# A change to a kernel

A Trainium2 kernel in raw Bass. Each change is traced through the code before it is run; then its result is given, and at the end why.

## The inputs

From the reference program:

~~~python
D_MODEL = 1024
BATCH = 1
SEQ = 256
DEPTH = 1
HEAD_DIM = 64
ATT_WIDTH = D_MODEL // 2
RWKV_WIDTH = D_MODEL - ATT_WIDTH
ATT_HEADS = ATT_WIDTH // HEAD_DIM
RWKV_HEADS = RWKV_WIDTH // HEAD_DIM
MIX_WIDTH = ATT_WIDTH + RWKV_WIDTH
DILATED_PATTERNS = ((128, 1), (512, 4), (2048, 16))
DECAY_LORA = 64
AAA_LORA = 64
GATE_LORA = 128
SHIFT_WIDTH = 3 * RWKV_WIDTH + DECAY_LORA + AAA_LORA + GATE_LORA
IN_WIDTH = 3 * ATT_WIDTH + SHIFT_WIDTH
PEER_N_KEYS = 128
PEER_N_EXPERTS = PEER_N_KEYS * PEER_N_KEYS
PEER_HEADS = 8
PEER_KEY_DIM = 256
PEER_TOPK = 16
PEER_TOKEN_BLOCK = 128
NORM_EPS = 1e-6
LNX_EPS = 64e-5
MASK_VALUE = -1e30
DEPTH_2 = 2
ROPE_THETA = 10000.0
GM_HEADS = D_MODEL // 2 // HEAD_DIM
GM_CHUNK = 128
NSA_HEADS = D_MODEL // 2 // HEAD_DIM
NSA_KV = NSA_HEADS // 4
NSA_HPG = NSA_HEADS // NSA_KV
CMP_LEN = 32
CMP_STRIDE = 16
SEL_BLOCK = 64
SEL_TOPN = 8
WINDOW = 512
Q_BLOCK = 128
POOL_WIDTH = D_MODEL // 2
POOL_WINDOWS = (2, 4, 8, 16)
S5_GROUP_CH = 16
def setup_inputs(seed=0):
    out = dict(first_inputs(seed))
    for name, value in second_inputs(seed + 1).items():
        if name != "x":
            out[name + "_2"] = value
    return out
def setup_inputs(seed=0):
    import zlib
    import numpy as np
    out = dict(_drawn_inputs(seed))
    spreads = {}
    factors = {'norm1_g': 2.911,
     'q_norm_g': 8.0,
     'k_norm_g': 8.0,
     'w_decay_up': 5.082,
     'k_k': 3.239,
     'lnx_g': 5.521,
     'lnx_b': 31.437,
     'norm2_g': 7.29}
    for name, (base, spread) in spreads.items():
        noise = np.random.default_rng([zlib.crc32(name.encode()), seed]).standard_normal(out[name].shape)
        drawn = base * np.exp(spread * noise) if base else spread * noise
        out[name] = __import__('jax').numpy.asarray(drawn.astype(out[name].dtype))
    for name, factor in factors.items():
        out[name] = (out[name] * factor).astype(out[name].dtype)
    return out
~~~

## The kernel

This version passes the check below. Parts that the changes do not touch are left out, as marked.

~~~python
from contextlib import ExitStack, contextmanager
import numpy as np
import concourse.bass as bass
from concourse import mybir
F32 = mybir.dt.float32
F32R = mybir.dt.float32r
U32 = mybir.dt.uint32
ACT = mybir.ActivationFunctionType
ALU = mybir.AluOpType
AXX = mybir.AxisListType.X
P = 128
S = 256
# ... lines 13 to 43 left out
MATS = ["ones", "ident", "blockones", "rotate"]
# ... lines 45 to 52 left out
def constant_matrices():
# ... lines 54 to 57 left out
    out[MAT["ones"]] = 1
# ... lines 59 to 76 left out
        after = (j > i) if d == 0 else (j < i)
# ... lines 78 to 92 left out
def over_tiles(eng, first, count, body):
    turns = count // RING if count >= 2 * RING else 0
# ... lines 95 to 98 left out
    for i in range(turns * RING, count):
        body(i, (first + i) % RING, (first + i) // RING)
def build(nc, A):
    with ExitStack() as ctx:
        def sb(name, shape, dt=F32, where=ctx):
            return where.enter_context(nc.sbuf_tensor(name, shape, dt))
        def sem(name):
            return ctx.enter_context(nc.semaphore(name))
# ... lines 107 to 116 left out
        mats = sb("mats", [P, len(MATS), P])
        mod = sb("mod", [P, 48])
        gs = sb("gs", [P, 2, KT])
        ps = ctx.enter_context(nc.psum_tensor("ps", [P, 8, 512], F32))
        loaded = [sem(f"tile_loaded{i}") for i in range(RING)]
        high_done = sem("high_done")
        tiles_freed = sem("tiles_freed")
        tiles_used = sem("tiles_used")
        table_in = sem("table_in")
        stored = sem("stored")
        tables = counter()
        sets = [[sem(f"stage{j}_{i}") for i in range(44)] for j in range(2)]
# ... lines 129 to 134 left out
        def mat(name):
            return mats[:, MAT[name], :]
        @contextmanager
        def stage():
            mine, other = sets[stages[0] % 2], sets[1 - stages[0] % 2]
            again = stages[0] > 0
            stages[0] += 1
            with nc.Block() as block:
                if again:
                    @block.gpsimd
                    def _(pool):
                        pool.sem_clear(range(other[0].num, other[0].num + len(other)))
                yield block, mine
        def take(count):
            stream[0] += count
            return stream[0] - count
        def refill(sp, first, count):
            def load(i, slot, turn):
                sp.wait_ge(tiles_freed, i + (first + 1))
                sp.dma_start(ring[:, slot, :], A["stream"][bass.ds(i + (first + RING), 1)]
                             .rearrange("a p n -> (a p) n")).then_inc(loaded[slot], 16)
            over_tiles(sp, first, min(count, TOTAL - RING - first), load)
        def split_no(tile):
            return tile - T_ADA
        def high(act, tile, turns=0):
            n = split_no(tile)
            act.wait_ge(loaded[tile % RING], turns * 16 + 16 * (tile // RING + 1))
            if n >= PAIRS:
                act.wait_ge(tiles_used, turns * RING + (n - PAIRS + 1))
            nc.scalar.activation(wh[:, n % PAIRS, :], ring[:, tile % RING, :], ACT.Copy).then_inc(high_done, 1)
        def low(dve, tile, turns=0):
            n = split_no(tile)
            dve.wait_ge(high_done, turns * RING + (n + 1))
            nc.vector.tensor_tensor(wl[:, n % PAIRS, :], ring[:, tile % RING, :],
                                    wh[:, n % PAIRS, :].bitcast(F32), ALU.subtract).then_inc(tiles_freed, 1)
        def product(out, tile, k, source, start, stop, turns=0, token_major=False, src=None):
            n = split_no(tile) % PAIRS
            cols = slice(k * S, (k + 1) * S) if token_major else slice(k * P, (k + 1) * P)
            w = wh[:, n, cols], wl[:, n, cols]
            for p, (a, b) in enumerate(((0, 0), (0, 1), (1, 0))):
                left, right = (source[b], w[a]) if token_major else (w[a], source[b])
                last = nc.tensor.matmul(out, left, right, start=(start and p == 0), stop=(stop and p == 2),
                                        skip_group_check=True)
            return last
        def product_both(out, tile, k, source, start, stop):
            n = split_no(tile) % PAIRS
            cols = slice(k * P, (k + 1) * P)
            nc.tensor.matmul(out, wh[:, n, cols], source.rearrange("p a t -> p (a t)"), start=start, stop=stop,
                             skip_group_check=True)
            return nc.tensor.matmul(out[:, 0:S], wl[:, n, cols], source[:, 0, :], start=False, stop=stop,
                                    skip_group_check=True)
        def split_high(act, src, gain, done):
            for k in range(KT):
                nc.scalar.activation(srch[:, k, :], src[:, k, :], ACT.Copy, scale=gain(k) if gain else 1.0
                                     ).then_inc(done, 1)
        def split_low(dve, src, gain, high_part, done):
            for k in range(KT):
# ... lines 192 to 197 stand in the diff
                def _(act):
                    for k in range(KT):
                        nc.scalar.activation(sq[:, k, :], xT[:, k, :], ACT.Square).then_inc(squared, 1)
                    act.wait_ge(scaled, 1)
                    nc.scalar.activation(rstd[:, :], rstd[:, :], ACT.Sqrt).then_inc(root, 1)
                @block.tensor
                def _(pe):
                    for k in range(KT):
                        pe.wait_ge(squared, k + 1)
                        last = nc.tensor.matmul(ps[:, 0, 0:S], mat("ones"), sq[:, k, :], start=(k == 0),
                                                stop=(k == KT - 1))
                    last.then_inc(summed, 1)
                @block.vector
                def _(dve):
                    n = counter()
                    dve.wait_ge(summed, 1)
                    nc.vector.tensor_scalar(rstd[:, :], ps[:, 0, 0:S], 1.0 / D, NORM_EPS, ALU.mult,
                                            ALU.add).then_inc(scaled, 1)
                    dve.wait_ge(root, 1)
                    nc.vector.reciprocal(rstd[:, :], rstd[:, :]).then_inc(v, 1)
                    dve.wait_ge(v, n())
                    for k in range(KT):
                        nc.vector.scalar_tensor_tensor(hT[:, k, :], xT[:, k, :], gain(k), rstd[:, :], ALU.mult,
                                                       ALU.mult).then_inc(v, n.one())
                    if shift:
                        for k in range(KT):
                            dve.wait_ge(v, k + 2)
                            nc.vector.tensor_scalar(hT[:, k, :], hT[:, k, :], shift(k), None, ALU.add)
        def mean_square(pe, squared, summed, bank=7):
            for k in range(KT):
                pe.wait_ge(squared, k + 1)
                last = nc.tensor.matmul(ps[:, bank, 0:S], mat("ones"), sq[:, k, :], start=(k == 0), stop=(k == KT - 1))
            last.then_inc(summed, 1)
        def sum_squares(pe, squared, begin, end):
            for k in range(begin, end):
                if squared:
                    pe.wait_ge(squared, k + 1)
                last = nc.tensor.matmul(ps[:, 7, 0:S], mat("ones"), sq[:, k, :], start=(k == 0), stop=(k == KT - 1),
                                        skip_group_check=True)
            return last
        def take_rstd(dve, summed, scaled, root, inverted, bank=7):
            dve.wait_ge(summed, 1)
            nc.vector.tensor_scalar(rstd[:, :], ps[:, bank, 0:S], 1.0 / D, NORM_EPS, ALU.mult, ALU.add
# ... lines 241 to 245 left out
        mats_in = sem("mats_in")
        with ExitStack() as tmp, stage() as (block, (c_ready, columns, v, squared, summed, scaled, root, inverted, vecs_in,
# ... lines 248 to 251 left out
            def _(sp):
                for i in range(RING):
                    sp.dma_start(ring[:, i, :], A["stream"][i]).then_inc(loaded[i], 16)
                refill(sp, first, 2)
                sp.dma_start(xT[:, :, :], A["xT"]).then_inc(x_in, 16)
                refill(sp, first + 2, T_ADA - 2)
            @block.scalar
            def _(act):
                act.dma_start(vecs[:, :], A["vecs"]).then_inc(vecs_in, 16)
# ... lines 261 to 296 left out
            def _(pe):
                def column(u):
                    pe.wait_ge(tiles_freed, KT * (u + 1))
                    for j in range(KT):
                        last = nc.tensor.matmul(ps[:, 0, u * KT + j:u * KT + j + 1], acc[:, u, j * P:(j + 1) * P],
                                                mat("ones")[:, 0:1], start=True, stop=True)
# ... lines 303 to 308 left out
            def _(pool):
                nc.gpsimd.memset(mat("ones"), 1.0).then_inc(ones_in, 1)
        late_in = [sem(f"late_in{i}") for i in range(LATE_RING)]
        late_used = sem("late_used")
        def late_load(sp, i):
            if i >= LATE_RING:
                sp.wait_ge(late_used, i - LATE_RING + 1)
            sp.dma_start(late_slot(i), A["ada_late"][i]).then_inc(late_in[i % LATE_RING], 16)
# ... lines 317 to 329 left out
        def late_column(pe):
            pe.wait_ge(late_used, KT)
            for j in range(KT):
                last = nc.tensor.matmul(ps[:, 7, j:j + 1], late_sum[:, j * P:(j + 1) * P], mat("ones")[:, 0:1],
# ... lines 334 to 336 left out
        def late_rows(pe, pair, bank):
            for n in range(2):
                i = 2 * pair + n
                pe.wait_ge(late_in[i % LATE_RING], 16 * (i // LATE_RING + 1))
                for half in range(2):
                    at = (2 * n + half) * QUARTER
                    last = nc.tensor.matmul(ps[at:at + QUARTER, bank, :], c_wide[:, i % KT, :],
# ... lines 344 to 346 left out
        def late_turn(u, rows):
            for c in range(4):
                at = 8 * u + 2 * c
                last = nc.tensor.matmul(ps[:, 7, at:at + 2], rows[:, c * P:(c + 1) * P],
                                        mat("pick")[:, 2 * QUARTER:2 * QUARTER + 2], start=True, stop=True)
# ... lines 352 to 357 left out
        def project(count, src, evacuate, tok_count=0, tok_evacuate=None, gain=None, copies=False, norm=None, keep=False,
                    stats=False, sums_only=False, late_count=0, loads=None, last_loads=None, pe_first=None):
            with ExitStack() as tmp, stage() as (block, (bank_free, src_high, src_low, squared, summed, scaled, root,
                                                         inverted, low_copied, normed, shifting, written, *_)):
                first = take(tok_count + count)
                low_part = sb(f"low_part{first}", [P, 2, S], where=tmp)
                whole = None if copies else sb(f"whole{first}", [P, 2, S], where=tmp)
                total = tok_count + count
                splits = min(total, TOTAL - AHEAD - first)
                def bank(i):
# ... lines 368 to 382 left out
                def _(act):
                    if norm:
                        for k in range(KT):
                            act.wait_ge(normed, k + 1)
                            if keep:
                                nc.scalar.activation(srch[:, k, :], src[:, k, :], ACT.Copy).then_inc(src_high, 1)
                            else:
                                nc.scalar.activation(srch[:, k, :], src[:, k, :], ACT.Identity, bias=norm[1](k)
# ... lines 391 to 402 left out
                        act.wait_ge(written, k + 1)
                        nc.scalar.activation(sq[:, k, :], xT[:, k, :], ACT.Square).then_inc(squared, 1)
                    def copy_low(i, turns=0):
                        act.wait_ge(tiles_used, turns * RING + (split_no(first + i) + 1))
                        b = bank(i) % 2
                        nc.scalar.activation(low_part[:, b, :], ps[:, b, S:2 * S], ACT.Copy).then_inc(low_copied, 1)
                    for i in range(tok_count):
                        high(act, first + AHEAD + i)
                    begin = tok_count
                    if not tok_count:
                        copy_low(0)
                        begin = 1
                    turns = 0 if late_count else (splits - begin) // RING
                    if turns >= 2:
                        with act.Fori(0, turns) as g:
                            for u in range(RING):
                                high(act, first + AHEAD + begin + u, g)
                                copy_low(begin + u, g)
                    else:
                        turns = 0
                    for i in range(begin + turns * RING, total):
                        if i < splits:
                            high(act, first + AHEAD + i)
                        copy_low(i)
                        if stats and i >= 2:
                            square(i - 2)
                    if stats:
                        square(count - 2)
                        square(count - 1)
                        if not sums_only:
                            act.wait_ge(scaled, 1)
                            nc.scalar.activation(rstd[:, :], rstd[:, :], ACT.Sqrt).then_inc(root, 1)
                @block.tensor
# ... lines 436 to 441 stand in the diff
                            pe.wait_ge(bank_free, i // 2 + 1)
                        for k in range(KT // 2):
                            src_k = i % 2 * (KT // 2) + k
                            if i < 2:
                                pe.wait_ge(src_low, src_k + 1)
                            for t in range(TT):
                                begins, ends = i % 2 == 0 and k == 0, i % 2 == 1 and k == KT // 2 - 1
                                cols = slice(t * P, (t + 1) * P)
                                last = product(ps[:, i // 2 % 2, t * S:(t + 1) * S], first + i, k,
                                               (srch[:, src_k, cols], srcl[:, src_k, cols]), begins and t == 0, ends,
                                               token_major=True)
                        last.then_inc(tiles_used, 1)
                    def tile(i, turns=0):
                        b = bank(i)
                        pe.wait_ge(tiles_freed, turns * RING + (first + i + 1))
                        pe.wait_ge(bank_free, turns * RING + (b + 1))
                        for k in range(KT):
                            if i == 0:
                                pe.wait_ge(src_low, k + 1)
                            last = product_both(ps[:, b % 2, :], first + i, k, srcs[:, k], k == 0, k == KT - 1)
                        last.then_inc(tiles_used, 1)
                    begin = tok_count
                    if gain:
                        tile(0)
                        mean_square(pe, squared, summed)
                        begin = 1
                    turns = (total - begin) // RING
                    if turns >= 2:
                        with pe.Fori(0, turns) as g:
                            for u in range(RING):
                                tile(begin + u, g)
                    else:
                        turns = 0
# ... lines 475 to 481 left out
                def _(dve):
                    dve.sem_inc(bank_free, 2)
                    if norm:
                        def low_of(k):
                            dve.wait_ge(src_high, k + 1)
                            if keep:
                                nc.vector.tensor_tensor(srcl[:, k, :], src[:, k, :], srch[:, k, :].bitcast(F32),
                                                        ALU.subtract).then_inc(src_low, 1)
                            else:
                                nc.vector.scalar_tensor_tensor(srcl[:, k, :], src[:, k, :], norm[1](k),
                                                               srch[:, k, :].bitcast(F32), ALU.add, ALU.subtract
                                                               ).then_inc(src_low, 1)
                        for k in range(KT + 2):
                            if k < KT:
                                nc.vector.scalar_tensor_tensor(src[:, k, :], xT[:, k, :], norm[0](k), rstd[:, :],
                                                               ALU.mult, ALU.mult
                                                               ).then_inc(shifting if keep and norm[1] else normed, 1)
                                if keep and norm[1]:
                                    dve.wait_ge(shifting, k + 1)
                                    nc.vector.tensor_scalar(src[:, k, :], src[:, k, :], norm[1](k), None, ALU.add
# ... lines 502 to 510 left out
                    def out(i, turns=0, at=None):
                        b, which = bank(i), (i if at is None else at) - tok_count
# ... lines 513 to 550 left out
        def swiglu(gain, aside=None, stats=False):
            with ExitStack() as tmp, stage() as (block, (src_high, src_low, squared, summed, scaled, root, inverted,
# ... lines 553 to 720 left out
        def attention(pairs, out, tag, late_of=None):
# ... lines 722 to 736 left out
            with ExitStack() as tmp, stage() as (block, (scored, shifted, maxed, exped, probs_ready, turned, turned_back,
# ... lines 738 to 752 left out
                def _(pe):
# ... lines 754 to 762 left out
                    def turn(p):
                        u = pairs[p]
                        pe.wait_ge(probs_ready, p + 1)
                        for x in range(2):
                            if p:
                                pe.wait_ge(turned_back, 2 * p - 1 + x)
                            for kt, tokens, n, at in blocks(u)[0]:
                                for m, t in enumerate(tokens):
# ... lines 771 to 773 left out
                                    if n == P:
                                        last = nc.tensor.transpose(dst, src, mat("ident"))
                                    else:
                                        last = nc.tensor.matmul(dst, src, mat("ident"), start=True, stop=True)
# ... lines 778 to 869 left out
                                nc.scalar.activation(own, own, ACT.Exp, bias=stat[:, p, 0, x, t:t + 1],
                                                     accum_out=stat[:, p, 1, x, t:t + 1]).then_inc(exped, 1)
                    def copy_turned(p):
                        if p >= 2:
                            act.wait_ge(mixed, p - 1)
                        found, W = blocks(pairs[p])
                        for x in range(2):
                            act.wait_ge(turned, 2 * p + 1 + x)
                            n = max(b[2] for b in found)
                            nc.scalar.activation(pT[0:n, p % 2, x, 0:W], ps[0:n, 4 + x, 0:W], ACT.Copy
                                                 ).then_inc(turned_back, 1)
                    def copy_out(group):
                        act.wait_ge(mixed, ends[group] + 1)
                        nc.scalar.activation(out[:, pairs[ends[group]]["j"], :], ps[:, 6 + group % 2, 0:S], ACT.Copy
                                             ).then_inc(out_copied, 1)
                    for step in range(NP + 4):
                        if step < NP:
                            exp(step)
                        if 2 <= step <= NP + 1:
                            copy_turned(step - 2)
                        if step >= 4 and step - 4 in ends:
                            copy_out(ends.index(step - 4))
        mixer = ExitStack()
        zT = sb("zT", [P, T_IN, S], where=mixer)
        vtok = sb("vtok", [P, TT, 512], where=mixer)
        wkv = ExitStack()
        alpha, beta, kappa, rho = (sb(n, [P, 2, 4, S], where=wkv) for n in ("alpha", "beta", "kappa", "rho"))
        gT = sb("gT", [P, 4, S], where=wkv)
        bonus = sb("bonus", [P, 4, S], where=wkv)
        ysum = sb("ysum", [P, 2, 512], where=wkv)
        carry = sb("carry", [P, 2, 4], where=wkv)
        LATE_W_IN, LATE_PREP = KT, 3 * KT
        def late_slot(i):
# ... lines 903 to 912 stand in the diff
        def copy_in(i, high_part, low_part):
            return nc.vector.tensor_tensor(one(zT, i), high_part, low_part, ALU.add)
        project(T_IN, hT, copy_in, T_IN_TOK,
                lambda i, src: nc.vector.tensor_copy(vtok[:, :, i * S:(i + 1) * S], src), copies=True,
                norm=(lambda k: gs[:, 0, k:k + 1], lambda k: mod[:, k:k + 1]), late_count=LATE_W_IN,
                last_loads=load_bias)
        with ExitStack() as tmp, stage() as (block, (squared, summed, scaled, root, inverted, spread, c0_ready, c_ready,
                                                     weighted, before_in, both_in, late_summed, late_copied,
                                                     late_turned, *_)):
            root_qk = gT[:, 0, :]
            c0 = sb("c0", [P, 14], where=tmp)
            shift_rest = sb("shift_rest", [P, 6, S], where=tmp)
            qk = zT[:, 0:8, :].rearrange("p a t -> p (a t)")
            zr = zT[:, 8:22, :]
            EARLY_SHIFTS = 6
            def shifted(i):
                return rho[:, i // 4, i % 4, :] if i < 8 else shift_rest[:, i - 8, :]
            @block.sync
            def _(sp):
                for i in range(LATE_W_IN + LATE_RING, LATE_PREP):
                    late_load(sp, i)
                sp.wait_ge(table_in, 16 * NH)
            @block.scalar
            def _(act):
                def weigh(i):
                    nc.scalar.activation(shifted(i), zr[:, i, :], ACT.Copy, scale=c0[:, i:i + 1]
                                         ).then_inc(weighted, 1)
                nc.scalar.activation(sq[:, :, :].rearrange("p a t -> p (a t)"), qk, ACT.Square).then_inc(squared, 1)
                act.wait_ge(c0_ready, 2)
                for i in range(EARLY_SHIFTS):
                    weigh(i)
                act.wait_ge(scaled, 1)
                nc.scalar.activation(root_qk, root_qk, ACT.Sqrt).then_inc(root, 1)
# ... lines 946 to 951 left out
            def _(pe):
                pe.wait_ge(mats_in, 16)
                pe.wait_ge(squared, 1)
                for pair in range(2):
                    for q in range(4):
                        last = nc.tensor.matmul(ps[quarter_rows(q), 0, 0:S],
                                                mat("pick")[:, pair * QUARTER:(pair + 1) * QUARTER],
# ... lines 959 to 964 left out
                for pair in range(2):
                    for q in range(4):
                        last = nc.tensor.matmul(ps[:, 1 + q, pair * S:(pair + 1) * S],
                                                mat(f"spread{pair}")[quarter_rows(q), :], root_qk[quarter_rows(q), :],
# ... lines 969 to 996 left out
                for i in range(EARLY_SHIFTS - 2):
                    shift(i)
                dve.wait_ge(summed, 1)
                nc.vector.tensor_scalar(root_qk, ps[:, 0, 0:S], 1.0 / HD, NORM_EPS, ALU.mult, ALU.add).then_inc(scaled, 1)
                for i in range(EARLY_SHIFTS - 2, EARLY_SHIFTS + 1):
                    shift(i)
                dve.wait_ge(root, 1)
                nc.vector.reciprocal(root_qk, root_qk).then_inc(inverted, 1)
                for i in range(EARLY_SHIFTS + 1, 14 + 2):
                    shift(i)
                dve.wait_ge(spread, 1)
                for b, name in enumerate(("q_norm_g", "k_norm_g")):
                    cols = slice(1024 * b, 1024 * b + 1024)
                    nc.vector.scalar_tensor_tensor(qk[:, cols], qk[:, cols], vec(name),
                                                   ps[:, 1 + 2 * b:3 + 2 * b, :].rearrange("p b n -> p (b n)"),
                                                   ALU.mult, ALU.mult)
                dve.wait_ge(late_summed, 1)
                dve.wait_ge(late_turned, 1)
                nc.vector.tensor_tensor(mod[:, 16:24], ps[:, 7, 0:KT], vec_all("ada_b")[:, 16:24], ALU.add)
                late_mod(1)
                late_mod(2)
            @block.gpsimd
            def _(pool):
                for i in range(14):
                    pool.wait_ge(both_in, i + 1)
                    nc.gpsimd.tensor_copy(zr[:, i, :], shifted(i))
        def head(tensor, i):
            return [tensor[x * HD:(x + 1) * HD, i, :] for x in range(2)]
        attention([dict(j=j, q=head(zT, j), k=head(zT, 4 + j), w=(S, S),
                        bias=bias[:, 2 * j:2 * j + 2, :, :].rearrange("p x t k -> p x (t k)"),
                        v=[[vtok[:, t, h * HD:(h + 1) * HD] for t in range(TT)] for h in (2 * j, 2 * j + 1)])
                   for j in range(4)], mix, "dilated", range(LATE_PREP, LATE_PREP + LATE_RING))
        attn.close()
# ... lines 1030 to 1047 stand in the diff
            def _(act):
                nc.scalar.activation(zT[0:64, 20, :], zT[0:64, 20, :], ACT.Tanh).then_inc(squashed, 1)
                nc.scalar.activation(zT[:, 21, :], zT[:, 21, :], ACT.Sigmoid).then_inc(squashed, 1)
                for d in range(2):
                    act.wait_ge(raised, 8 * d + 8)
                    for j in range(4):
                        bank, col = 4 * d + j // 2, j % 2 * S
                        nc.scalar.activation(logw[:, d, j, :], ps[:, bank, col:col + S], ACT.Sigmoid,
                                             bias=vec("w_decay0", 4 * d + j)).then_inc(sig_done, 1)
                        nc.scalar.activation(aa[:, d, j, :], ps[:, bank + 2, col:col + S], ACT.Sigmoid,
# ... lines 1058 to 1065 stand in the diff
                        nc.tensor.matmul(ps[:, bank, col:col + S], lora[0:64, d, j * P:(j + 1) * P], zT[0:64, 20, :],
                                         start=True, stop=True).then_inc(raised, 1)
                        nc.tensor.matmul(ps[:, bank + 2, col:col + S], lora[64:128, d, j * P:(j + 1) * P],
                                         zT[64:128, 20, :], start=True, stop=True).then_inc(raised, 1)
# ... lines 1070 to 1075 stand in the diff
                    nc.vector.tensor_scalar(kk[:, j, :], kT[:, j, :], vec("k_k", j), None, ALU.mult).then_inc(v, 1)
                nc.vector.tensor_scalar(omka[:, :], vec_all("k_a"), -1.0, 1.0, ALU.mult, ALU.add)
                dve.wait_ge(v, 4)
                nc.vector.tensor_tensor(sq[:, 0:4, :], kk[:, :, :], kk[:, :, :], ALU.mult)
                nc.vector.tensor_scalar(half_rk[:, :], vec_all("r_k"), 0.5, None, ALU.mult)
        with ExitStack() as tmp, stage() as (block, (summed, gated, kk_ready, exp_in, exps, v, kb_ready, bonus_sum, g_done,
                                                     kk_root, kk_inverted, spread, kd_in, carry_in, late_copied,
                                                     late_turned, mod_in, *_)):
            DECAY = float(np.exp(-0.5))
            cum = zT[:, 0:8, :].rearrange("p (d a) t -> p d a t", d=2)
            inv2 = hT[:, :, :].rearrange("p (d a) t -> p d a t", d=2)
            kk_root_at = sq[:, 0, :]
            kd = [vtok[:, :, :].rearrange("p a (b t) -> p (a b) t", t=S), sq[:, 4:8, :]]
            bonus_k = sq[:, 0:4, :]
            def spread_out(j):
                return ps[:, 4 + j if j < 3 else 1, 0:S]
            off = logw[:, :, :, :]
            mid = sb("mid", [P, 2, 8], where=tmp)
            @block.tensor
            def _(pe):
                for j in range(4):
                    last = nc.tensor.matmul(ps[quarter_rows(j), 1, 0:S], mat("pick")[:, 0:QUARTER], sq[:, j, :],
                                            start=True, stop=True)
                last.then_inc(summed, 1)
                for j in range(4):
                    nc.tensor.matmul(ps[:, 2 + j // 2, j % 2 * S:j % 2 * S + S], g_up[:, j * P:(j + 1) * P],
                                     zT[:, 21, :], start=True, stop=True).then_inc(gated, 1)
                pe.wait_ge(kk_inverted, 1)
                for j in range(4):
                    last = nc.tensor.matmul(spread_out(j), mat("spread0")[quarter_rows(j), :],
                                            kk_root_at[quarter_rows(j), :], start=True, stop=True)
                last.then_inc(spread, 1)
                pe.wait_ge(late_copied, 1)
                late_turn(3, ysum[:, 0, :]).then_inc(late_turned, 1)
                pe.wait_ge(kb_ready, 4)
                for b in range(2):
                    nc.tensor.matmul(ps[:, 4 + b, :], mat("blockones"), bonus_k[:, 2 * b:2 * b + 2, :].rearrange(flat),
# ... lines 1113 to 1135 left out
            def _(dve):
# ... lines 1137 to 1139 left out
                for d in range(2):
                    for j in range(4):
                        for c in range(2):
                            cols = slice(c * P, c * P + P)
                            nc.vector.tensor_tensor_scan(cum[:, d, j, cols], mat("ones"), logw[:, d, j, cols], 0.0,
# ... lines 1145 to 1187 left out
                for b in range(2):
                    nc.vector.tensor_tensor(bonus[:, 2 * b:2 * b + 2, :].rearrange(flat), ps[:, 4 + b, :],
                                            vT[:, 2 * b:2 * b + 2, :].rearrange(flat), ALU.mult)
        feat.close()
# ... lines 1192 to 1194 left out
        with stage() as (block, (turned, *_)):
# ... lines 1196 to 1198 left out
            def _(pe):
                for n, (_, src, c) in enumerate(jobs):
                    for j in range(4):
                        last = nc.tensor.transpose(ps[:, n, j * P:(j + 1) * P], src[:, j, c * P:(c + 1) * P],
                                                   mat("ident"))
# ... lines 1204 to 1228 left out
        def half_mat(name, d, part=slice(0, P)):
            return mats[part, MAT[name], d * HALF:(d + 1) * HALF]
# ... lines 1231 to 1238 left out
        for first_chunk in (True, False):
            chunk = [0, 1] if first_chunk else [1, 0]
            cols = [slice(c * P, c * P + P) for c in chunk]
            with stage() as (block, (lt_done, x0_done, extra_done, w, *each)):
# ... lines 1243 to 1251 left out
                def _(pe):
                    def blocks_of(d, bank, left, right, counted):
                        for at in range(NH):
                            for b in range(2):
                                r = half_rows(b)
                                last = nc.tensor.matmul(ps[r, bank, at * HALF:(at + 1) * HALF], left[r, at, :],
# ... lines 1258 to 1271 left out
                    def with_state(d, bank, left, matrix, ends):
                        for h in range(NH):
                            at = place_of(h)
                            dst = ps[:, bank, at * HD:(at + 1) * HD]
# ... lines 1276 to 1400 left out
                def _(dve):
                    def mask_extra(lv, q):
                        dst, mask = ((MT, "strict"), (N1, "upto"), (N2, "upto"))[lv]
                        dve.wait_ge(extra_done, 2 * lv + q + 1)
                        for d in range(2):
                            at = 4 * (q ^ d)
                            nc.vector.tensor_tensor(dst[d][:, at:at + 4, :],
                                                    ps[:, G_BANK[d], :].rearrange("p (h t) -> p h t", t=P),
                                                    every_head(mat(f"{mask}{d}"), 4), ALU.mult).then_inc(masked[d], 1)
# ... lines 1410 to 1430 left out
                    for lv in range(len(LEVELS)):
                        if lv < 3:
                            mask_extra(lv, 0)
                        for d in range(2):
                            for matrix, bank, done, ready in ((X, 1, x_done, x_ready), (XT, 2, xt_done, xt_ready)):
# ... lines 1436 to 1439 left out
                                nc.vector.tensor_tensor(matrix[d][:, :, :], matrix[d][:, :, :], bank_heads(d, bank),
# ... lines 1441 to 1466 left out
        with ExitStack() as tmp, stage() as (block, (v, centred, squared, root, normed, turned, root_in, *_)):
            st = sb("st", [P, 2, 16], where=tmp)
            y = ysum[:, :, :].rearrange("p c (h e) -> p (c h) e", e=HD)
            ysq = sq[:, 0:4, :].rearrange("p a t -> p (a t)").rearrange("p (h e) -> p h e", e=HD)
            @block.scalar
            def _(act):
                act.wait_ge(centred, 1)
                nc.scalar.activation(ysq, y, ACT.Square).then_inc(squared, 1)
                act.wait_ge(root_in, 1)
                nc.scalar.activation(st[:, 1, :], st[:, 1, :], ACT.Sqrt).then_inc(root, 1)
            @block.vector
            def _(dve):
                n = counter()
                nc.vector.tensor_reduce(st[:, 0, :], y, AXX, ALU.add).then_inc(v, n.one())
                dve.wait_ge(v, n.now)
                nc.vector.tensor_scalar(st[:, 0, :], st[:, 0, :], 1.0 / HD, None, ALU.mult).then_inc(v, n.one())
                dve.wait_ge(v, n.now)
                nc.vector.tensor_tensor(y, y, st[:, 0, :].unsqueeze(2).broadcast_to([P, 16, HD]),
                                        ALU.subtract).then_inc(centred, 1)
                dve.wait_ge(squared, 1)
                nc.vector.tensor_reduce(st[:, 1, :], ysq, AXX, ALU.add).then_inc(v, n.one())
                dve.wait_ge(v, n.now)
                nc.vector.tensor_scalar(st[:, 1, :], st[:, 1, :], 1.0 / HD, 64e-5, ALU.mult,
                                        ALU.add).then_inc(root_in, 1)
                dve.wait_ge(root, 1)
                nc.vector.reciprocal(st[:, 1, :], st[:, 1, :]).then_inc(v, n.one())
                dve.wait_ge(v, n.now)
                nc.vector.tensor_tensor(y, y, st[:, 1, :].unsqueeze(2).broadcast_to([P, 16, HD]),
                                        ALU.mult).then_inc(normed, 1)
                for j in range(4):
                    dve.wait_ge(turned, j + 1)
                    nc.vector.tensor_scalar(mix[:, 4 + j, :], ps[:, j, 0:S], vec("lnx_g", j), vec("lnx_b", j),
                                            ALU.mult, ALU.add).then_inc(v, n.one())
                dve.wait_ge(v, n.now)
                nc.vector.tensor_tensor(mix[:, 4:8, :], mix[:, 4:8, :], bonus[:, :, :], ALU.add).then_inc(v, n.one())
                dve.wait_ge(v, n.now)
# ... lines 1503 to 1514 stand in the diff
            return lambda i, src: nc.vector.scalar_tensor_tensor(one(xT, i), src, mod[:, col:col + 8][:, bass.ds(i, 1)],
                                                                 one(xT, i), ALU.mult, ALU.add)
        project(T_OUT, mix, add_gated(16), stats=True, sums_only=True)
        peer = ExitStack()
        h_tok = sb("h_tok", [P, TT, D], where=peer)
        experts = sb("experts", [P, TT, SLOTS], U32, where=peer)
        gates = sb("gates", [P, TT, SLOTS], where=peer)
        best = sb("best", [P, TT, NH, TOPK], where=peer)
        digits = sb("digits", [P, TOPK], where=peer)
        scores = [free[:, :, :].rearrange("p k t -> p (k t)").rearrange("p (s h n) -> p s h n", s=2, h=NH)
                  for free in (mix, sq)]
        ROWS = 8
        DIAGS = 4
        HEADS = TT * NH
        LOOKAHEAD = 2
        row_in = [sem(f"row_in{i}") for i in range(ROWS)]
        chosen, picked = sem("chosen"), sem("picked")
        with ExitStack() as tmp, stage() as (block, (counted, exp_in, exped, gates_done, dotted, gelued, weighed,
                                                     diag_ready, v_used, y_copied, turned, shifted, normed, src_high,
                                                     src_low, low_copied, query_out, keys_in, scored, score_copied,
                                                     h_turned, h_copied, half_summed, summed, scaled, root, root_turned,
                                                     inverted, shift_high, shift_low, whole_out, const_out,
                                                     second_high, second_low, *_)):
            queries = sb("queries", [P, 4, S], where=tmp)
            low_part = sb("query_low", [P, 2, S], where=tmp)
            whole = sb("query_whole", [P, 2, S], where=tmp)
            const = sb("query_const", [P, 2], where=tmp)
            shifts = sb("shifts", [P, KT, 2], F32R, where=tmp)
            rstd_tok = sb("rstd_tok", [P, TT], where=tmp)
            subkeys = sb("subkeys", [P, 2, NE], where=tmp)
            row = sb("row", [P, ROWS, 2 * D], where=tmp)
            diag = sb("diag", [P, DIAGS, P], where=tmp)
# ... lines 1547 to 1566 left out
            def _(sp):
                sp.dma_start(subkeys[:, :, :], A["subkeys"]).then_inc(keys_in, 16)
# ... lines 1569 to 1577 left out
            def _(pool):
                nc.gpsimd.iota(digits[:, :], [[1, TOPK]], base=0, channel_multiplier=0,
                               allow_small_or_imprecise_dtypes=True).then_inc(counted, 1)
                for s in range(TT * SLOTS):
# ... lines 1582 to 1586 left out
                    pool.indirect_dma_start(
                        out=row[:, s % ROWS, :], out_offset=None, in_=A["peer_uv"],
# ... lines 1589 to 1591 left out
            def _(pe):
# ... lines 1593 to 1630 left out
                def turn_h():
                    pe.wait_ge(normed, KT)
                    for t in range(TT):
                        for k in range(KT):
                            last = nc.tensor.transpose(ps[:, 2 * t + k // 4, k % 4 * P:k % 4 * P + P],
                                                       hT[:, k, t * P:(t + 1) * P], mat("ident"))
# ... lines 1637 to 1640 left out
                for t in range(TT):
                    last = nc.tensor.transpose(root_bank[:, t * P:(t + 1) * P], rstd[:, t * P:(t + 1) * P], mat("ident"))
# ... lines 1643 to 1652 left out
                def turn(t):
                    pe.wait_ge(query_out, T_QUERY)
                    pe.wait_ge(score_copied, 2 * NH)
                    for half in range(2):
                        pe.wait_ge(y_copied, 2 * t + half + 1)
                        for k in range(half * KT // 2, (half + 1) * KT // 2):
                            last = nc.tensor.transpose(turned_bank(t, k), y_tok[:, t, k * P:(k + 1) * P], mat("ident"))
# ... lines 1660 to 1692 left out
            def _(act):
# ... lines 1694 to 1748 left out
                for s in range(TT * SLOTS):
# ... lines 1750 to 1764 left out
                    nc.scalar.activation(diag[:, s % DIAGS, :], mat("ident"), ACT.Copy, scale=weights[:, s:s + 1]
# ... lines 1766 to 1973 left out
        even_in = sem("even_in")
        def load_even(sp):
            for dst, name in ((ws[:, :, :], "gm_w"), (gb[:, :, :], "gm_b"), (cos[:, :], "cos"), (sin[:, :], "sin"),
# ... lines 1977 to 1979 left out
                sp.dma_start(dst, A[name]).then_inc(even_in, 16)
        project(T_EV, hT, lambda i, a, b: nc.vector.tensor_tensor(one(ez, i), a, b, ALU.add),
                T_EV_TOK, lambda i, src: nc.vector.tensor_copy(et[:, :, i * S:(i + 1) * S], src), copies=True,
                norm=(norm_w(0, 1), None), keep=True, loads=load_even)
        with ExitStack() as tmp, stage() as (block, (gelu_u, gelu_v, root_in, root, v, normed, w_masked, gated, sig, rotated,
# ... lines 1985 to 2014 left out
            def _(pe):
                for n, i in enumerate(roped):
                    nc.tensor.matmul(ps[:, n // 2, n % 2 * S:n % 2 * S + S], mat("rotate"), ez[:, i, :], start=True,
# ... lines 2018 to 2042 left out
                nc.tensor.matmul(ps[:, 5, S:S + NC_CMP], mat("rotate"), kraw[:, :], start=True, stop=True
                                 ).then_inc(keys_rot, 1)
            @block.vector
            def _(dve):
# ... lines 2047 to 2056 left out
                causal_w = mat("upto0").unsqueeze(1).broadcast_to([P, NH, P])
# ... lines 2058 to 2143 left out
        dt_ready, args, trig, table_steps = sem("dt_ready"), sem("args"), sem("trig"), sem("table_steps")
        s5_in, norm_ready, norm_inverted = sem("s5_in"), sem("norm_ready"), sem("norm_inverted")
# ... lines 2146 to 2170 left out
        def load_s5(sp):
            sp.dma_start(s5_b[:, :, :, :], A["s5_b"]).then_inc(s5_in, 16)
            sp.dma_start(s5_c[:, :, :, :], A["s5_c"]).then_inc(s5_in, 16)
            sp.dma_start(s5_bt[:, :, :, :], A["s5_bt"]).then_inc(s5_in, 16)
# ... lines 2175 to 2274 left out
        def prepare_products():
            for g in range(4):
                for part in range(2):
                    for i in range(4):
                        at = (g % 2 * 2 + part) * P
                        nc.tensor.matmul(ps[quarter(i), 4 + g // 2, at:at + P], s5_blt[:, part, 4 * g + i, :], mat("ident"),
# ... lines 2281 to 2288 left out
        with ExitStack() as tmp, stage() as (block, (pool_in, v, pooled, mapped, fed, multiplied, summed, scanned, turned,
# ... lines 2290 to 2313 left out
            def _(sp):
                sp.dma_start(pw[:, :, :], A["pool_w"].rearrange("g c d -> c g d")).then_inc(pool_in, 16)
                sp.dma_start(inv_count[:, :, :], A["inv_count"]).then_inc(pool_in, 16)
            @block.tensor
            def _(pe):
# ... lines 2319 to 2327 left out
                def read_out(g):
# ... lines 2329 to 2333 left out
                    for n, (b, part, ready, count) in enumerate(terms):
                        pe.wait_ge(ready, count)
# ... lines 2336 to 2444 left out
        with ExitStack() as tmp, stage() as (block, (sig_done, multiplied, *_)):
# ... lines 2446 to 2460 left out
            def _(act):
                for i in range(T_GLU):
# ... lines 2463 to 2466 left out
                    nc.scalar.activation(sg[:, i % 2, :], ps[:, i, S:2 * S], ACT.Sigmoid).then_inc(sig_done, 1)
            @block.vector
            def _(dve):
                for i in range(T_GLU):
                    low(dve, first + AHEAD + i)
                    dve.wait_ge(sig_done, i + 1)
# ... lines 2473 to 2479 left out
        with stage() as (block, (finished, *_)):
# ... lines 2481 to 2485 left out
            def store(eng, k):
                eng.wait_ge(finished, k + 2)
                eng.dma_start(A["out"].rearrange("(k p) t -> p k t", p=P)[:, k:k + 2, :], hT[:, k:k + 2, :]
# ... lines 2489 to 2505 left out
def layout(a):
# ... lines 2507 to 2547 left out
    out["mats"] = constant_matrices().transpose(1, 0, 2)
    out["lora_up"] = np.concatenate([f["w_decay_up"][0].transpose(1, 0, 2), f["a_gate_up"][0].transpose(1, 0, 2)], 0)
    out["g_up"] = f["g_up"][0]
# ... lines 2551 to 2602 left out
~~~

## The check

Each version is built for the chip and then run in the instruction-level simulator with its race detector on. The run must end, and the outputs must be finite and agree with the reference within bounds. A version can fail by a data race, a semaphore race, a deadlock, NaN or inf, wrong values, a read of memory that it has not written, or a refusal by the build. The simulator fills memory that was never written with NaN and refuses most reads of bytes that still belong to an earlier tile. The race detector takes semaphore waits and drains, with what follows from them, as order. Queue order serves between TensorE's matmuls and transposes, except in the row-tile case below; on another engine it does not order a compute instruction's write after an earlier compute instruction's read, whatever the distance. It also counts as data races, when nothing orders them, two engines on one PSUM bank and 32-partition quadrant, reads included; two matmuls from different row tiles of one tiling mode into one bank and quadrant; and two Pool instructions in which different Q7 cores both read or both write the same 16 partitions, the cores being counted from each operand's start partition. A wait on an engine's compute instruction covers its earlier compute instructions. Most reads of SBUF or PSUM bytes last written under another tensor's name are refused, padding included.

## Change 1, to the kernel above

~~~diff
--- before.py
+++ after.py
@@ -192,6 +192,10 @@
                 dve.wait_ge(high_part, k + 1)
                 nc.vector.scalar_tensor_tensor(srcl[:, k, :], src[:, k, :], gain(k) if gain else 1.0,
                                                srch[:, k, :].bitcast(F32), ALU.mult, ALU.subtract).then_inc(done, 1)
+        def keep_warm(pe, bank, count):
+            for _ in range(count):
+                nc.tensor.matmul(ps[:, bank, :], mat("ones"), mats[:, 0:4, :].rearrange("p a b -> p (a b)"), start=True,
+                                 stop=True)
         def rms_norm(gain, shift):
             with stage() as (block, (squared, summed, scaled, root, v, *_)):
                 @block.scalar
@@ -436,6 +440,8 @@
                 def _(pe):
                     if pe_first:
                         pe_first()
+                    if norm:
+                        keep_warm(pe, 4, 2)
                     for i in range(tok_count):
                         pe.wait_ge(tiles_freed, first + i + 1)
                         if i % 2 == 0:
@@ -903,10 +909,13 @@
             slot = i % LATE_RING
             return (alpha, beta, kappa)[slot // 2][:, slot % 2].rearrange("p a t -> p (a t)")
         late_sum = hT[:, 0:4, :].rearrange("p a t -> p (a t)")
+        lora = bonus[:, :, :].rearrange("p (d b) t -> p d (b t)", d=2)
+        lora_in = sem("lora_in")
         attn = ExitStack()
         bias = sb("bias", [P, NH, TT, S], where=attn)
         def load_bias(sp):
             sp.dma_start(mats[:, 1:, :], A["mats"][:, 1:, :]).then_inc(mats_in, 16)
+            sp.dma_start(lora, A["lora_up"]).then_inc(lora_in, 16)
             for h in range(NH):
                 sp.dma_start(bias[:, h, :, :], A["attn_bias"][h].rearrange("(t p) k -> p t k", p=P)
                              ).then_inc(table_in, 16)
@@ -1030,18 +1039,16 @@
         rT, kT, vT = zT[:, 8:12, :], zT[:, 12:16, :], zT[:, 16:20, :]
         flat = "p a t -> p (a t)"
         feat = ExitStack()
-        lora = sb("lora", [P, 2, 512], where=feat)
         g_up = sb("g_up", [P, 512], where=feat)
         logw = sb("logw", [P, 2, 4, S], where=feat)
         aa = sb("aa", [P, 2, 4, S], where=feat)
         kk = sb("kk", [P, 4, S], where=feat)
         omka = sb("omka", [P, 4], where=feat)
         half_rk = sb("half_rk", [P, 4], where=feat)
-        with stage() as (block, (ups_in, squashed, raised, sig_done, v, *_)):
+        with stage() as (block, (up_in, squashed, raised, sig_done, v, *_)):
             @block.sync
             def _(sp):
-                sp.dma_start(lora[:, :, :], A["lora_up"]).then_inc(ups_in, 16)
-                sp.dma_start(g_up[:, :], A["g_up"]).then_inc(ups_in, 16)
+                sp.dma_start(g_up[:, :], A["g_up"]).then_inc(up_in, 16)
                 for i in range(LATE_PREP + LATE_RING, ADA_LATE):
                     late_load(sp, i)
             @block.scalar
@@ -1058,8 +1065,8 @@
                                              bias=vec("a_gate0", 4 * d + j)).then_inc(sig_done, 1)
             @block.tensor
             def _(pe):
-                pe.wait_ge(ups_in, 32)
-                pe.wait_ge(squashed, 2)
+                pe.wait_ge(lora_in, 16)
+                pe.wait_ge(squashed, 1)
                 for d in range(2):
                     for j in range(4):
                         bank, col = 4 * d + j // 2, j % 2 * S
@@ -1070,6 +1077,7 @@
                 pe.wait_ge(sig_done, 4)
                 for pair in range(LATE_PREP // 2, ADA_LATE // 2):
                     late_rows(pe, pair, 0)
+                pe.wait_ge(up_in, 16)
             @block.vector
             def _(dve):
                 for j in range(4):
@@ -1503,12 +1511,14 @@
                 nc.vector.tensor_tensor(mix[:, 4:8, :], mix[:, 4:8, :], gT[:, :, :], ALU.mult)
             @block.tensor
             def _(pe):
+                keep_warm(pe, 6, 7)
                 pe.wait_ge(normed, 1)
                 for j in range(4):
                     for c in range(2):
                         last = nc.tensor.transpose(ps[:, j, c * P:(c + 1) * P], ysum[:, c, j * P:(j + 1) * P],
                                                    mat("ident"))
                     last.then_inc(turned, 1)
+                keep_warm(pe, 6, 4)
         wkv.close()
         mixer.close()
         def add_gated(col):
~~~

### Trace

1. Hunks in order.
 - `keep_warm` is added: `count` matmuls, stationary `mat("ones")`, moving `mats[:, 0:4, :]` (4 x 128 = 512 fp32 columns), output `ps[:, bank, :]`.
 - `project`: TensorE calls `keep_warm(pe, 4, 2)` when `norm` is set. Bank 4, mats 0..3.
 - `lora` becomes a view of `bonus`, with new semaphore `lora_in`; `load_bias` also loads `lora`.
 - The `lora` tensor in `feat` goes, `ups_in` becomes `up_in`, and one DMA is removed from that stage.
 - TensorE there waits `lora_in` 16 and `squashed` 1 in place of `ups_in` 32 and `squashed` 2.
 - `pe.wait_ge(up_in, 16)` is added at the end of that TensorE queue.
 - The group-norm stage gets `keep_warm(pe, 6, 7)` before and `keep_warm(pe, 6, 4)` after the transposes.

2. Operand legality of `keep_warm`. The output is 512 fp32 in one bank, 2 KiB. The Trainium skill gives 512 columns as the limit of one matmul output, so it fits exactly. The stationary is [128, 128] fp32 and the moving operand is [128, 512] fp32, both in SBUF. `mats[:, 0:4, :]` rearranged to `p (a b)` is contiguous. `start=True, stop=True` opens and closes each group alone. This is legal.

3. Who writes `mats[:, 0:4, :]` before each call? `MATS = ["ones", "ident", "blockones", "rotate"]` puts ones at index 0, ident at 1, blockones at 2 and rotate at 3. The moving operand therefore needs all four matrices.
 - Index 0: `nc.gpsimd.memset(mat("ones"), 1.0).then_inc(ones_in, 1)` in the first stage.
 - Index 1 and up: `sp.dma_start(mats[:, 1:, :], A["mats"][:, 1:, :]).then_inc(mats_in, 16)` inside `load_bias`.
 `mats` is allocated once, by `sb("mats", [P, len(MATS), P])`, so no other tensor supplies those bytes under that name.

4. When does `load_bias` run? It is passed as `last_loads=load_bias` to `project(T_IN, hT, ...)`. That call also passes `norm=(lambda k: gs[:, 0, k:k + 1], ...)`, so `if norm:` is true there. The DMA and the new `keep_warm(pe, 4, 2)` are thus in the same stage, on different queues. The new matmuls stand at the head of the TensorE queue, before the first `pe.wait_ge(tiles_freed, first + i + 1)`. `pe_first` is not given in this call. No wait on `mats_in` stands before them; the first printed one is `pe.wait_ge(mats_in, 16)` in the following stage, ahead of `mat("pick")`.

5. Could an earlier stage have loaded matrices 1..3? The printed first stage uses only `mat("ones")[:, 0:1]` and fills it with the memset. `late_column` also takes only `mat("ones")`, and `mean_square` likewise. The only printed load of indices 1.. is in `load_bias`, and its count, 16 on `mats_in`, is met by that one DMA. Lines 261 to 296 are left out, but a load there would make this DMA a repeat. On the printed lines the bytes of ident, blockones and rotate have no writer before this stage.

6. Is the fault a race or a read before any write? The sync lines of `project` (368 to 382) are left out, so the exact place of `last_loads` is not visible. If it follows the refills, as the name says, its DMA comes after waits `sp.wait_ge(tiles_freed, i + (first + 1))`. `tiles_freed` is raised by `low`, which waits for `high_done`, and `high` waits `act.wait_ge(tiles_used, ... n - PAIRS + 1)`. `tiles_used` is raised in this stage by TensorE after `keep_warm`. Late refills can therefore put the DMA after the warm-up reads. The pair would then be ordered, in the wrong direction: the read is first and finds bytes never written. If the DMA is issued early instead, read and write are unordered. In both cases the first warm-up matmul has no reason to find the matrices present: it needs no tile of this stage, while a DMA carries about 2 µs of fixed cost by the Trainium skill.

7. Does the unused result excuse the read? Bank 4 of this output has no printed reader in that stage, but the matmul itself reads unwritten SBUF, which the simulator fills with NaN. The check names the unwritten read as a failure in itself.

8. Remaining places: `lora` as a view. `bonus` is [P, 4, S]; `"p (d b) t -> p d (b t)"` with d=2 gives [P, 2, 512], the shape of the old tensor. TensorE reads `lora[0:64, d, ...]` after `pe.wait_ge(lora_in, 16)`, the full increment of the one DMA. The visible write to `bonus` is `nc.vector.tensor_tensor(bonus[:, 2 * b:2 * b + 2, :]...` in the next stage, after this block ends. `late_slot` uses `alpha`, `beta` and `kappa`, not `bonus`. This closes.

9. `squashed` 1 instead of 2. The increments are Tanh on `zT[0:64, 20, :]`, then Sigmoid on `zT[:, 21, :]`, both on ScalarE, a strict FIFO by the Trainium skill. Value 1 covers the Tanh. The matmuls raising `raised` read only `zT[0:64, 20, :]` and `zT[64:128, 20, :]`. `zT[:, 21, :]` is read with `g_up` in the next stage, past the block end. `up_in` gets 16 from the one remaining DMA, and `pe.wait_ge(up_in, 16)` matches it. This closes.

10. Group-norm warm-up: bank 6. VectorE reads `ps[:, j, 0:S]` for j 0..3 and ScalarE works on SBUF (`ysq`, `st`). No printed access meets bank 6. By then `mats` has been loaded and waited for through `mats_in`. The same holds for the later `project(T_EV, ...)`. These calls close; only the first normed project fails.

11. Weighing. The changed `lora` path, the reduced counts and bank 6 hold. The fault met first is `keep_warm(pe, 4, 2)` in `project(T_IN, ...)`: it reads `mats[:, 1:4, :]` with no wait on `mats_in`, in the very stage whose sync queue brings those bytes. With the read at the head of the queue, it meets memory never written; an unordered DMA write behind it is the second possibility. The forecast is a failure by a read of unwritten memory.

Verdict before the run: it reads memory that it has not written, or goes out of bounds (chance of passing: 4 in 100).

### Result

The version read memory that it had not written, or went out of bounds.

~~~text
RuntimeError: Attempt to read data for sbuf tensor mats (id: 16) accessed memory that's partially uninitialized
~~~

## Trying a fix

Steps 3 to 6 found this: the message's partially uninitialized `mats` is `mats[:, 0:4, :]` in `keep_warm(pe, 4, 2)`, where only index 0 is written. The repair tried here supplies a moving operand already present, `mat("ones")`.

~~~diff
--- before.py
+++ after.py
@@ -194,6 +194,6 @@
                                                srch[:, k, :].bitcast(F32), ALU.mult, ALU.subtract).then_inc(done, 1)
         def keep_warm(pe, bank, count):
-            for _ in range(count):
-                nc.tensor.matmul(ps[:, bank, :], mat("ones"), mats[:, 0:4, :].rearrange("p a b -> p (a b)"), start=True,
+            for n in range(4 * count):
+                nc.tensor.matmul(ps[:, bank, n % 4 * P:(n % 4 + 1) * P], mat("ones"), mat("ones"), start=True,
                                  stop=True)
         def rms_norm(gain, shift):
~~~

Both operands are now the memset matrix that the first stage already used, and the DMA into `mats[:, 1:, :]` touches none of its bytes. Four 128-column matmuls replace each 512-column one, in the same bank and at the same queue positions, each a closed group. The remaining risk is a left-out user of `bonus` during the earlier `lora` load, or of bank 4 or 6. The printed lines show none, so a pass is likely. Chance of passing: 86 in 100.

The patched version passed the check.

The run confirms that the patch cures the fault in the simulator; the patched version was not run on a chip. It adds no wait and keeps every warm-up at its place. It gives up the 512-column shape: `count` now stands for groups of four 128-column matmuls, in all callers. The "only index 0" of the cause rests partly on left-out lines. The hunks of change 1 were run only together, so none is proven alone.

## Why change 1 failed

The deciding rule, that a read of memory which the version has not written is a failure, comes from the check, which makes no exception for a product that nobody reads. Before the change, the first printed use of the loaded matrices, `mat("pick")`, stood behind `pe.wait_ge(mats_in, 16)`.

On a chip the products would be garbage in bank 4, which no printed line reads in that stage. Damage is therefore unlikely, but the start flags of bank 4's next matmuls are partly left out.

The trace in hindsight. The forecast of the trace was right, and steps 3 to 5 decided it. Step 5 leaned on the left-out part of the first stage, and step 6 on the left-out sync lines of `project`. The result settles that the matrices were not all present at the read. It does not show whether the DMA is also unordered with it, as step 6 allowed, and the patched version no longer reads those bytes there. It passes with the `lora` view, the lower `squashed` count, `up_in` and the bank 6 warm-ups still in place, which supports steps 8 to 10 in the simulator; for step 10 it does so with the new operand.

To carry over. When a change adds an instruction, even a dummy one, check at each place where it runs that all the bytes its operands read have been written by then, with the write ordered before the read, even if nobody reads the product.
